# A change to a kernel

A Trainium2 kernel in raw Bass. Each change is traced through the code before it is run; then its result is given, and at the end why.

## The inputs

From the reference program:

~~~python
D_MODEL = 1024
BATCH = 1
SEQ = 512
DEPTH = 1
DEC_BATCH = 1
DEC_SEQ = 64
PAST_LEN = 512
CHUNK = 64
Q_BLOCK = 128
EPS = 1e-6
SSM_HEADS = 16
SSM_HEAD_DIM = 64
SSM_INNER = SSM_HEADS * SSM_HEAD_DIM
SSM_GROUPS = 2
SSM_STATE = 128
CONV_W = 4
CONV_DIM = SSM_INNER + 2 * SSM_GROUPS * SSM_STATE
SB_HEADS = 8
SB_HEAD_DIM = 64
SB_INNER = SB_HEADS * SB_HEAD_DIM
MEM_LEN = 256
MEM_HEADS = 4
MEM_HEAD_DIM = D_MODEL // MEM_HEADS
MOE_GROUPS = 4
EXPERTS_PER_GROUP = 4
N_EXPERTS = MOE_GROUPS * EXPERTS_PER_GROUP
TOP_K_INNER = 2
D_FF_EXPERT = 512
IN_SIZES = (SSM_INNER, CONV_DIM, SSM_HEADS, SB_INNER, SB_INNER, SB_INNER, D_MODEL, D_MODEL)
IN_COLS = sum(IN_SIZES)
kernel_name = "hybrid_ssd_stickbreak_hmoe_stream_step"
~~~

The reference program's inputs, by name, type and shape:

~~~text
x_prompt: float32 [1, 512, 1024]
x_sample: float32 [1, 64, 1024]
cache_sb_k: float32 [1, 1, 512, 8, 64]
cache_sb_v: float32 [1, 1, 512, 8, 64]
state_ssm: float32 [1, 1, 16, 64, 128]
state_conv: float32 [1, 1, 3, 1536]
cache_mem_k: float32 [1, 1, 256, 4, 256]
cache_mem_v: float32 [1, 1, 256, 4, 256]
mem_prompt: float32 [1, 256, 1024]
norm_mix: float32 [1, 1024]
w_in: float32 [1, 1024, 6160]
conv_w: float32 [1, 4, 1536]
conv_b: float32 [1, 1536]
dt_bias: float32 [1, 16]
a_log: float32 [1, 16]
d_skip: float32 [1, 16]
ssm_norm: float32 [1, 1024]
w_ssm_br: float32 [1, 1024, 1024]
w_sb_br: float32 [1, 512, 1024]
w_out: float32 [1, 1024, 1024]
norm_mem_q: float32 [1, 1024]
norm_mem_kv: float32 [1, 1024]
w_mem_q: float32 [1, 1024, 1024]
w_mem_kv: float32 [1, 1024, 2048]
w_mem_o: float32 [1, 1024, 1024]
norm_ffn: float32 [1, 1024]
w_group_router: float32 [1, 1024, 4]
w_expert_router: float32 [1, 1024, 16]
w_gate_e: float32 [1, 16, 1024, 512]
w_up_e: float32 [1, 16, 1024, 512]
w_down_e: float32 [1, 16, 512, 1024]
norm_final: float32 [1024]
~~~

## The kernel

This version passes the check below. Parts that the changes do not touch are left out, as marked.

~~~python
from contextlib import ExitStack
import numpy as np
import concourse.bass as bass
from concourse import mybir
F32 = mybir.dt.float32
F32R = mybir.dt.float32r
U32 = mybir.dt.uint32
BF16 = mybir.dt.bfloat16
ACT = mybir.ActivationFunctionType
ALU = mybir.AluOpType
AX = mybir.AxisListType
P = 128
D = 1024
KD = D // P
LP, LS = 512, 64
T = LP + LS
CH = [(0, 128), (128, 128), (256, 128), (384, 128), (512, 64)]
NC_ = len(CH)
PAST = 512
NH, HD, NS = 16, 64, 128
SBH = 8
MH, MHD, ML = 4, 256, 256
NE, FF, TOPG, EPG = 16, 512, 4, 4
CONV_C = 12
# ... lines 25 to 29 left out
C_Z, C_X, C_DT, C_Q, C_K, C_V, C_GS, C_GB = 0, 1024, 2560, 2576, 3088, 3600, 4112, 5136
# ... lines 31 to 75 left out
def encoder_step(nc, I, O):
    ctx = ExitStack()
    with ctx:
# ... lines 79 to 86 left out
        ps = ctx.enter_context(nc.psum_tensor("ps", [P, 8 * 512], F32))
        bank = lambda b, n=1: ps[:, b * 512:(b + n) * 512]
        def pair(b, np_=P):
            return bank(b, 2)[:np_].rearrange("p (h n) -> p h n", h=2)[:, :, 0:T // 2]
        def halves(ap):
            return ap.rearrange("p (h n) -> p h n", h=2)
# ... lines 93 to 96 left out
        HTH, HTH_F, HTH_END = A.guarded(KD, T)
        A.back(NC_ * D)
        HT, HT_F, HT_END = A.guarded(KD, T)
        IDENT = A.view(P)
# ... lines 101 to 112 left out
        HCOL = A.view(4)
# ... lines 114 to 149 left out
        LB = [A.view(1280) for _ in range(2)]
        ZSB.append(A.view(1280))
        A.back(base)
        LBH = [A.view(1280) for _ in range(2)]
# ... lines 154 to 159 left out
        ZS = A.view(KD, T)
# ... lines 161 to 163 left out
        UD, AD = A.view(T), A.view(T)
        TAIL = A.view(2, 3, CONV_C)
        TAILR = A.view(2, P)
# ... lines 167 to 173 left out
        HS = A.view(2, 2, 512)
# ... lines 175 to 180 left out
        CR, DR, TE, CD, WRW = (A.view(NC_, NH) for _ in range(5))
        H0R = A.view(8, P)
# ... lines 183 to 288 left out
        wh_ready, wl_ready = sem("wh_ready"), sem("wl_ready")
# ... lines 290 to 306 left out
        z_masked, sp_raw, lh_ready, ll_ready, s_psum, u_ready, w_ready, pv_psum, ysb_ready = (
            sem(n) for n in ("z_masked", "sp_raw", "lh_ready", "ll_ready", "s_psum", "u_ready", "w_ready", "pv_psum", "ysb_ready"))
        def cols(w, c0, n):
            return w.rearrange("(k p) n -> p k n", p=P)[:, :, c0:c0 + n]
        w_in = I["w_in"][0]
        tiles = []
        def add_tiles(w, c0, n, width=256):
            first = len(tiles)
            for c in range(0, n, width):
                tiles.append(([(0, cols(w, c0 + c, width))], width))
            return first
        W_K = add_tiles(w_in, C_K, 512)
# ... lines 319 to 326 stand in the diff
            tiles.append(([(0, cols(I["w_ssm_br"][0], c, P)), (8, cols(I["w_sb_br"][0], c, P))], P))
        W_O = add_tiles(I["w_out"][0], 0, D)
        W_KV = add_tiles(I["w_mem_kv"][0], 0, 2 * D)
        W_MQ = add_tiles(I["w_mem_q"][0], 0, D)
        W_MO = add_tiles(I["w_mem_o"][0], 0, D)
# ... lines 332 to 340 left out
        def w_hi(n):
            return r32(tile_view(HI[n % NHI] if n < W_MO + 2 else HI_MO[n - W_MO - 2], n))
        def w_lo(n):
            return r32(tile_view(RAW[n % NRAW], n))
        def split_high(act, n):
            if NHI <= n < W_MO + 2:
                act.wait_ge(*retire[n - NHI])
            act.wait_ge(ring_loaded[n % NRAW], landed[n])
            nc.scalar.copy(w_hi(n), tile_view(RAW[n % NRAW], n)).then_inc(wh_ready, 1)
        def split_low(dve, n):
            dve.wait_ge(wh_ready, n + 1)
            raw = tile_view(RAW[n % NRAW], n)
            nc.vector.tensor_tensor(r32(raw), raw, w_hi(n), ALU.subtract).then_inc(wl_ready, 1)
# ... lines 354 to 359 left out
        xb_psum, xr_ready, conv_done, xc_ready = (sem(n) for n in ("xb_psum", "xr_ready", "conv_done", "xc_ready"))
        zt_psum, zt_ready = sem("zt_psum"), sem("zt_ready")
        dt_psum = sem("dt_psum")
        dve_dt, act_dt = sem("dve_dt"), sem("act_dt")
        pads = sem("pads")
        tail_rows = sem("tail_rows")
        pre_psum, pre_dve, pre_act = sem("pre_psum"), sem("pre_dve"), sem("pre_act")
# ... lines 367 to 386 left out
        for first, count, psum, groups in ((W_K, 4, kv_psum, NC_), (W_Q, 2, q_psum, 2), (W_X, 6, xb_psum, 2),
                                           (W_Z, 4, zt_psum, 2), (W_DT, 1, dt_psum, 1), (W_O, 4, wo_psum, NC_),
# ... lines 389 to 391 left out
        for c in range(KD):
            retire[W_M + 2 * c] = (gb_psum, c + 1)
            retire[W_M + 2 * c + 1] = (sb_psum, c + 1) if c else (br_psum, 1)
# ... lines 395 to 424 left out
        def norm_stat(i, src, n, scratch):
# ... lines 426 to 430 left out
            nc.scalar.activation(RI[:n, sl], RL[:n, sl], ACT.Exp, scale=-0.5).then_inc(ri_ready, 1)
# ... lines 432 to 472 left out
        def row_index(dve, e0, e1):
            slots = bank(7)[:, 5 * e0:5 * e1].rearrange("p (e n) -> p e n", n=5)
            go(dve, nc.vector.tensor_copy(TMP2[:, 0, e0:e1], slots[:, :, 0]))
            nc.vector.scalar_tensor_tensor(out=IDX.bitcast(U32)[:, e0:e1], in0=TMP2[:, 0, e0:e1], scalar=float(P),
                                           in1=slots[:, :, 1], op0=ALU.mult, op1=ALU.add).then_inc(idx_ready, 1)
# ... lines 478 to 544 left out
        def gates_out(dve, e0, e1):
# ... lines 546 to 549 left out
            v.tensor_tensor(GATE[:, e0:e1], GATE2[:, e0:e1], slots[:, :, 4], ALU.add).then_inc(idx_ready, 1)
# ... lines 551 to 665 left out
        def expert_tiles(name, e):
            w = I[name][0, e].rearrange("(p k) f -> p k f", p=P)
            nk = w.shape[1] // 2
# ... lines 669 to 695 left out
        def expert_low(dve, t):
# ... lines 697 to 699 left out
            nc.vector.tensor_tensor(e_lo(t), e_raw(t), e_hi(t), ALU.subtract).then_inc(wl_ready, 1)
# ... lines 701 to 742 left out
        def half_rows(pe, t, b, gth, gtl, h):
            pe.wait_ge(wl_ready, len(tiles) + t + 1)
# ... lines 745 to 750 left out
        def half_down(pe, t, heth, hetl, h):
            pe.wait_ge(wl_ready, len(tiles) + t + 1)
# ... lines 753 to 801 left out
        def experts_act(act):
            def silu(e):
# ... lines 804 to 806 left out
                nc.scalar.activation(SG, bank(2), ACT.Silu).then_inc(sg_ready, 1)
# ... lines 808 to 947 left out
        def overflow_dve(e, j):
            dve = nc.vector
            dve.tensor_scalar(PC.unsqueeze(2), POSM[:, :, bass.ds(e, 1)], -float(P * j), None, ALU.add).then_inc(g_ready, 1)
# ... lines 951 to 957 left out
            dve.tensor_tensor(GATEO[:, 0:1], SLOTO[:, 2:3], SLOTO[:, 3:4], ALU.add).then_inc(idx_ready, 1)
            dve.wait_ge(idx_ready, 12 + nth(e, j, 4))
            dve.tensor_tensor(GATEO[:, 1:2], GATEO[:, 0:1], SLOTO[:, 4:5], ALU.add).then_inc(idx_ready, 1)
            dve.scalar_tensor_tensor(out=IDXO.bitcast(U32), in0=SLOTO[:, 0:1], scalar=float(P), in1=SLOTO[:, 1:2],
                                     op0=ALU.mult, op1=ALU.add).then_inc(idx_ready, 1)
# ... lines 963 to 969 left out
        def overflow_act(e, j):
            act = nc.scalar
            act.wait_ge(ew_used, ew(e, j, 0))
            act.activation(SG, bank(2), ACT.Silu).then_inc(sg_ready, 1)
# ... lines 974 to 1018 left out
        def add_rows(pool, rows, index, done):
            for i in range(2):
                for m, (t0, n) in enumerate(CH):
                    if i or done:
                        pool.wait_ge(rows_added[m], ROWS_BASE[m] + done + 16 * i)
                    pool.indirect_dma_start(X[:n, m, :], None, rows,
                                            bass.IndirectOffsetOnAxis(ap=index.bitcast(U32)[:n, i, m:m + 1], axis=0),
                                            compute_op=ALU.add).then_inc(rows_added[m], 16)
        def moe_act(act):
# ... lines 1028 to 1030 left out
            nc.scalar.activation(E4, E4, ACT.Exp).then_inc(route_exp, 1)
            nc.scalar.activation(EX, EX, ACT.Exp).then_inc(route_exp, 1)
# ... lines 1033 to 1040 left out
        def moe_dve(dve):
# ... lines 1042 to 1054 left out
            for m, (_, n) in enumerate(CH):
                dve.wait_ge(rows_added[m], ROWS_BASE[m] + 32)
                dve.wait_ge(sc_psum, m + 1)
                nc.vector.tensor_tensor(X[:n, m, :], X[:n, m, :], bank(SC_BANK[m], 2)[:n], ALU.add).then_inc(x3_ready, 1)
# ... lines 1059 to 1069 left out
        def _(sp):
# ... lines 1071 to 1075 left out
            def load(n):
                if n >= NRAW:
                    sp.wait_ge(*retire[n - NRAW])
                for k0, src in tiles[n][0]:
                    sp.dma_start(tile_view(RAW[n % NRAW], n)[:, k0:k0 + src.shape[1], :], src).then_inc(ring_loaded[n % NRAW], 16)
# ... lines 1081 to 1092 left out
            sp.wait_ge(ysb_ready, 5)
            sp.wait_ge(out_stored, 16 * KV_STORES)
            sp.dma_start(H0R, I["state_ssm"][0, 0].rearrange("h q n -> (h q) n").rearrange("(b p) n -> p b n", p=P)
# ... lines 1096 to 1112 left out
        def _(pool):
            for m in (IDENT, ):
# ... lines 1115 to 1120 left out
            for m, op, step, cm in ((IDENT, ALU.not_equal, -1, 1), (TSUF, ALU.is_ge, -1, 1),
                                    (TINC, ALU.is_ge, 1, -1), (TSTR, ALU.is_gt, 1, -1)):
                pool.affine_select(out=m, in_=m, compare_op=op, fill=1.0 if m is IDENT else 0.0, base=0,
                                   pattern=[[step, P]], channel_multiplier=cm).then_inc(consts, 1)
            pool.dma_start(CTXR[0:36, :], I["state_conv"][0, 0].rearrange("j (c p) -> (j c) p", p=P)).then_inc(wr_loaded, 16)
            for i, name in enumerate(("dt_bias", "a_log", "d_skip")):
                pool.dma_start(HCOL[0:NH, i:i + 1], I[name].rearrange("a h -> h a")).then_inc(wr_loaded, 16)
# ... lines 1128 to 1152 left out
            pool.wait_ge(ysb_ready, 5)
            pool.wait_ge(out_stored, 16 * KV_STORES)
            nc.gpsimd.memset(XC[:, :, T:TS], 0.0).then_inc(pads, 1)
            for s, name in ((0, "conv_prompt"), (1, "conv_sample")):
                pool.wait_ge(tail_rows, s + 1)
                out_dma(pool, O[name][0, 0].rearrange("j (c p) -> (j c) p", p=P), TAILR[0:36, s, :])
            pool.wait_ge(out_stored, 16 * stored[0])
            pool.wait_ge(dve_dt, 12)
            nc.gpsimd.memset(HS[:, 0], 0.0).then_inc(pads, 1)
            nc.gpsimd.memset(ZERO, 0.0).then_inc(pads, 1)
            pool.wait_ge(vec_ready, 5)
            for g in range(2):
                nc.gpsimd.tensor_tensor(DD[g], bc(IDENT.unsqueeze(1), [P, 4, P]),
                                        bc(DP[:, 4 * g:4 * g + 4].unsqueeze(2), [P, 4, P]), ALU.mult).then_inc(dd_ready, 1)
            for v in range(10):
                c, g = divmod(v, 2)
                if v == 0:
                    pool.wait_ge(xc_ready, CONV_C)
# ... lines 1171 to 1185 left out
                nc.scalar.copy(OT[:, 2 * h + dc, :], bank(4 + 2 * dc, 2)[:, 0:T]).then_inc(ot_ready, 1)
                act.wait_ge(ot_ready, 2 * h + dc + 1)
                act_high(OTH[:, 2 * h + dc, :], OT[:, 2 * h + dc, :])
        def act_ht(i):
# ... lines 1190 to 1195 stand in the diff
            nc.scalar.preload_act_table_set("natural_log_exp_and_others")
        @block.scalar
        def _(act):
            for name, r in (("norm_mix", 0), ("norm_mem_kv", 8), ("ssm_norm", 16), ("norm_mem_q", 24), ("norm_ffn", 32),
# ... lines 1200 to 1205 left out
            for i, (src, n) in enumerate(srcA):
                act.wait_ge(x_loaded[i] if i < NC_ else mem_loaded[i - NC_], 16)
                norm_stat(i, src, n, SQ)
                if i == 2:
                    split_high(act, 0)
                if 2 <= i < 5:
                    act_ht(i - 2)
                if i == 4:
                    act_ht(3)
                    act_ht(4)
                    split_high(act, 1)
            for i in range(20):
# ... lines 1218 to 1221 left out
                if m == 4:
                    split_high(act, t + 2)
            split_high(act, W_X)
            split_high(act, W_X + 1)
# ... lines 1226 to 1229 left out
            def softplus_log(u):
# ... lines 1231 to 1236 left out
                nc.scalar.activation(lb, lb, ACT.Exp, scale=-1.0).then_inc(z_exp, 1)
                act.wait_ge(z_exp, u + 1)
                nc.scalar.activation(lb, lb, ACT.Ln, bias=1.0).then_inc(l_ready, 1)
            for i in range(U_ + 3):
                if i >= 3:
                    act.wait_ge(u_ready, i - 2)
                    z = ZSB[(i - 3) % 6]
                    nc.scalar.activation(z, z, ACT.Exp).then_inc(w_ready, 1)
                if i < U_:
                    softplus_log(i)
            act.wait_ge(ysb_ready, 5)
            act.wait_ge(out_stored, 16 * KV_STORES)
            for i in range(CONV_C + 1):
                if i < CONV_C:
# ... lines 1251 to 1257 left out
                    nc.scalar.copy(XR[i % 3][:, 518:582], b[:, 512 + LP - h:512 + h]).then_inc(xr_ready, 1)
                    if i % 2:
                        split_high(act, W_X + 2 + i // 2)
                if i >= 1:
                    j = i - 1
# ... lines 1263 to 1273 stand in the diff
            act.wait_ge(act_dt, 1)
            nc.scalar.activation(AD[0:NH, :], AD[0:NH, :], ACT.Exp, scale=-1.0).then_inc(act_dt, 1)
# ... lines 1276 to 1286 stand in the diff
                if v >= 2:
                    act.wait_ge(intra_psum, v - 1)
                b = cum_banks(v)
                nc.scalar.activation(CE[v % 2], b, ACT.Exp).then_inc(ec_ready, 1)
                for h in range(8):
                    last = nc.scalar.activation(SEG[v % 2][:, h, :], b[:, h, :], ACT.Relu, scale=-1.0,
                                                bias=CR[:, c, 8 * g + h:8 * g + h + 1])
# ... lines 1294 to 1299 stand in the diff
            act.wait_ge(yz_done, 10)
            for i in range(KD):
                nc.scalar.activation(r32(ZSH[:, i, :]), ZS[:, i, :], ACT.Copy, scale=G_SSM[:, i:i + 1]).then_inc(ah_ready, 1)
                if i >= 2:
                    act.wait_ge(sq_sum, max(1, i - 2))
                nc.scalar.activation(SQT[i % 2], ZS[:, i, :], ACT.Square).then_inc(sq_ready, 1)
            def token_scale():
# ... lines 1307 to 1309 left out
                nc.scalar.activation(RB, RB, ACT.Exp, scale=-0.5).then_inc(rb_ready, 1)
            for c in range(KD):
# ... lines 1312 to 1314 left out
                nc.scalar.activation(halves(GS[c % 2]), pair(0), ACT.Sigmoid).then_inc(gs_ready, 1)
# ... lines 1316 to 1318 left out
                nc.scalar.activation(halves(GB[c % 2]), pair(2), ACT.Sigmoid).then_inc(gb_ready, 1)
                split_high(act, W_M + 2 * c + 2)
                if c == 0:
                    token_scale()
                if c < KD - 1:
                    split_high(act, W_M + 2 * c + 3)
# ... lines 1325 to 1330 left out
            for n in range(W_O + 1, W_KV + 2):
                split_high(act, n)
            for t in range(8):
# ... lines 1334 to 1336 left out
                split_high(act, W_KV + 2 + t)
# ... lines 1338 to 1341 left out
                if 2 <= t < NC_ + 2:
                    t0, n = CH[t - 2]
                    act.wait_ge(ht_ready, N_G + t - 1)
                    act_high(HTH2[:, :, t0:t0 + n], HT[:, :, t0:t0 + n])
            def query_out(j):
# ... lines 1347 to 1349 left out
                if j % 4 == 3:
                    split_high(act, W_MQ + 2 + j // 4)
            for j in range(4):
                query_out(j)
            for a in range(20):
# ... lines 1355 to 1359 left out
                nc.scalar.activation(PX[a % 2][:n, :], bank(a % 2)[:n, 0:ML], ACT.Exp, bias=NM[:n, a:a + 1],
# ... lines 1361 to 1366 left out
                if a in (9, 13):
                    split_high(act, W_MO + 2 + (a > 9))
# ... lines 1369 to 1376 left out
        def _(dve):
# ... lines 1378 to 1386 left out
            def tokens_low(m):
                t0, n = CH[m]
                act_low(dve, A_HT + m + 1, HT[:, :, t0:t0 + n], HTH[:, :, t0:t0 + n])
# ... lines 1390 to 1397 left out
            split_low(dve, 0)
# ... lines 1399 to 1410 left out
            split_low(dve, 1)
            scale(5)
            scale(6)
            split_low(dve, 2)
            gain(5)
            gain(6)
            for n in range(3, W_Q + 2):
                split_low(dve, n)
            for i in range(4):
                dve.wait_ge(q_psum, i + 1)
                nc.vector.tensor_scalar(halves(QT[:, i, :]), pair(2 * (i % 2)), HD ** -0.5, None,
                                        ALU.mult).then_inc(q_ready, 1)
                if i % 2:
                    split_low(dve, W_X + i // 2)
# ... lines 1425 to 1431 left out
            def log_sum(u):
                dve.wait_ge(l_ready, u + 1)
                nc.vector.scalar_tensor_tensor(out=LB[u % 2], in0=ZSB[u % 6], scalar=0.0, in1=LB[u % 2],
                                               op0=ALU.max, op1=ALU.add).then_inc(sp_raw, 1)
            def log_low(u):
                dve.wait_ge(lh_ready, u + 1)
                for k0, k1 in ((0, 896), (1024, 1280)) if u < SBH else ((0, 1280), ):
                    last = nc.vector.tensor_tensor(r32(LB[u % 2])[:, k0:k1], LB[u % 2][:, k0:k1], r32(LBH[u % 2])[:, k0:k1],
# ... lines 1440 to 1444 left out
            def ysb_out(g):
                if g < 4:
                    dve.wait_ge(pv_psum, 2 * (g + 1))
                    nc.vector.tensor_copy(YSBT[:, g, 0:LP], bank(6 + g % 2)).then_inc(ysb_ready, 1)
                else:
                    dve.wait_ge(pv_psum, U_)
                    nc.vector.tensor_copy(YSBT[:, :, LP:T],
                                          bank(6 + g % 2)[:, 0:256].rearrange("p (h t) -> p h t", h=4)).then_inc(ysb_ready, 1)
# ... lines 1453 to 1472 left out
            nc.vector.tensor_copy(SELP[0:NH], bc(IDENT[0:NH, 0:NH].unsqueeze(2), [NH, NH, HD])).then_inc(vec_ready, 1)
            for i in range(CONV_C):
# ... lines 1475 to 1479 left out
                dve.wait_ge(xr_ready, i + 1)
                dve.wait_ge(conv_step, 4 * i + 1)
                nc.vector.tensor_copy(TAIL[:, 0, :, i:i + 1], xr[:, 512:515].unsqueeze(2))
                nc.vector.tensor_copy(TAIL[:, 1, :, i:i + 1], xr[:, 579:582].unsqueeze(2))
                nc.vector.tensor_scalar(cv[:, 0:579], xr[:, 0:579], CW[:, 0, i:i + 1], CB[:, i:i + 1],
                                        ALU.mult, ALU.add).then_inc(conv_step, 1)
                for j in range(1, 4):
                    dve.wait_ge(conv_step, 4 * i + 1 + j)
                    o = nc.vector.scalar_tensor_tensor(out=cv[:, 0:579], in0=xr[:, j:j + 579],
                                                       scalar=CW[:, j, i:i + 1], in1=cv[:, 0:579],
                                                       op0=ALU.mult, op1=ALU.add)
# ... lines 1491 to 1498 stand in the diff
            dve.wait_ge(dp_psum, 1)
# ... lines 1500 to 1512 stand in the diff
            dve.wait_ge(act_dt, 4)
            dve.wait_ge(dve_dt, 4)
            nc.vector.tensor_scalar(DTA[0:NH, :], DTT[0:NH, :], HCOL[0:NH, 3:4], -1.0, ALU.mult, ALU.mult).then_inc(dve_dt, 1)
            dve.wait_ge(dve_dt, 5)
            nc.vector.tensor_tensor_scan(CUM[0:NH, :], RST[0:NH, :], DTA[0:NH, :], 0.0, ALU.mult, ALU.add).then_inc(dve_dt, 1)
            dve.wait_ge(dve_dt, 6)
            last_cum = CUM[0:NH, :].rearrange("p (c t) -> p c t", t=P)[:, :, P - 1:P]
            nc.vector.tensor_tensor(DIAG[0:NH], bc(IDENT[0:NH, 0:NH].unsqueeze(1), [NH, NC_, NH]),
                                    bc(last_cum, [NH, NC_, NH]), ALU.mult).then_inc(dve_dt, 1)
            nc.vector.tensor_copy(CUM3[0:NH, :], CUM[0:NH, :]).then_inc(dve_dt, 1)
            dve.wait_ge(dve_dt, 8)
            nc.vector.tensor_tensor(DTA[32:32 + NH, :], CUM[0:NH, :], CUM3[0:NH, :], ALU.subtract).then_inc(dve_dt, 1)
            dve.wait_ge(dve_dt, 9)
            nc.vector.tensor_copy(CUM3[32:32 + NH, :], DTA[32:32 + NH, :]).then_inc(dve_dt, 1)
            dve.wait_ge(dve_dt, 10)
# ... lines 1528 to 1545 stand in the diff
                if v >= 2:
                    dve.wait_ge(st_psum, v - 1)
                    dve.wait_ge(intra_psum, v - 1)
                nc.vector.tensor_copy(BROW[v % 2], bank(0)[:, 0:P])
# ... lines 1550 to 1556 left out
            for v in range(10):
                c, g = divmod(v, 2)
                sq = 0 if c < 4 else 1
                dve.wait_ge(e_ready, v + 1)
                dve.wait_ge(sx_done, v + 1)
                nc.vector.tensor_tensor(SEG[v % 2], SEG[v % 2], bc(CBM[v % 2].unsqueeze(1), [P, 8, P]),
# ... lines 1563 to 1572 stand in the diff
                hs = HS[:, sq, g, :].rearrange("p (h q) -> p h q", h=8)
                nc.vector.tensor_tensor(hs, hs, bc(CD[:, c, 8 * g:8 * g + 8].unsqueeze(2), [P, 8, HD]),
                                        ALU.mult).then_inc(h_dec, 1)
                dve.wait_ge(st_psum, v + 1)
                dve.wait_ge(h_dec, v + 1)
                nc.vector.tensor_tensor(HS[:, sq, g, :], HS[:, sq, g, :], bank(6), ALU.add).then_inc(h_ready, 1)
# ... lines 1579 to 1583 left out
            for i in range(KD):
                dve.wait_ge(ah_ready, A_ZS + i + 1)
                dve.wait_ge(sq_ready, i + 1)
                nc.vector.scalar_tensor_tensor(out=r32(ZS[:, i, :]), in0=ZS[:, i, :], scalar=G_SSM[:, i:i + 1],
                                               in1=r32(ZSH[:, i, :]), op0=ALU.mult, op1=ALU.subtract).then_inc(al_ready, 1)
                if i >= 1:
                    if i >= 2:
                        dve.wait_ge(sq_sum, i - 1)
                    nc.vector.tensor_tensor(RB, SQT[0] if i == 1 else RB, SQT[i % 2], ALU.add).then_inc(sq_sum, 1)
# ... lines 1593 to 1595 left out
            for c in range(KD):
                dve.wait_ge(gs_ready, c + 1)
                nc.vector.tensor_tensor(GS[c % 2], GS[c % 2], RB, ALU.mult).then_inc(gs_scaled, 1)
                split_low(dve, W_M + 2 * c + 2)
# ... lines 1600 to 1603 left out
                nc.vector.tensor_tensor(halves(M1[c % 2]), pair(4), halves(GS[c % 2]), ALU.mult).then_inc(m1_done, 1)
                dve.wait_ge(sb_psum, c + 1)
                dve.wait_ge(gb_ready, c + 1)
                nc.vector.tensor_tensor(halves(MG[:, c, :]), pair(6), halves(GB[c % 2]), ALU.mult).then_inc(m2_done, 1)
                dve.wait_ge(m1_done, c + 1)
                dve.wait_ge(m2_done, c + 1)
                nc.vector.tensor_tensor(MG[:, c, :], MG[:, c, :], M1[c % 2], ALU.add).then_inc(mg_ready, 1)
                if c < KD - 1:
                    split_low(dve, W_M + 2 * c + 3)
                act_low(dve, A_MG + c + 1, MG[:, c, :], MGH[:, c, :])
            def add_last(dve, xv, b, count, done):
                nc.vector.tensor_tensor(xv, xv, bank(b)[0:LS, 0:256], ALU.add).then_inc(half_added, 1)
                dve.wait_ge(half_added, count)
                nc.vector.tensor_tensor(xv, xv, bank(b)[LS:, 0:256], ALU.add).then_inc(done, 1)
            def add_rows(psum, done, split):
                for i in range(4 * NC_):
# ... lines 1620 to 1625 left out
                    if m < NC_ - 1:
                        nc.vector.tensor_tensor(xv, xv, bank(i % 4)[:n, 0:256], ALU.add).then_inc(done, 1)
                    else:
                        add_last(dve, xv, i % 4, t + 1, done)
                    if m == NC_ - 1:
                        split_low(dve, split[t])
# ... lines 1632 to 1634 left out
            split_low(dve, W_O + 1)
            add_rows(wo_psum, x1_ready, [W_O + 2, W_O + 3, W_KV, W_KV + 1])
            for t in range(8):
                split_low(dve, W_KV + 2 + t)
# ... lines 1639 to 1641 left out
                if 1 <= t < NC_ + 1:
                    t0, n = CH[t - 1]
                    norm_gain(dve, N_G + t - 1, G_MQ, n, 4, HT[:, :, t0:t0 + n])
                if 2 <= t < NC_ + 2:
                    t0, n = CH[t - 2]
                    act_low(dve, A_HT2 + t - 1, HT[:, :, t0:t0 + n], HTH2[:, :, t0:t0 + n])
# ... lines 1648 to 1653 left out
            split_low(dve, W_MQ + 2)
# ... lines 1655 to 1668 left out
            for a in range(20):
                n = CH[a % 5][1]
                if a in (2, 5, 7, 11, 15):
                    split_low(dve, W_MQ + 3 + (2, 5, 7, 11, 15).index(a))
# ... lines 1673 to 1694 left out
            def ffn_gain(m):
                t0, n = CH[m]
                dve.wait_ge(tp_psum, N_I + m + 1)
                nc.vector.tensor_copy(HT[:, :, t0:t0 + n], norm_banks(N_I + m, 4)[:, :, 0:n]).then_inc(ht_ready, 1)
            for m, (_, n) in enumerate(CH):
                for t in range(4):
                    dve.wait_ge(mo_psum, 4 * m + t + 1)
                    xv = X[:n, m, 256 * t:256 * (t + 1)]
                    if m < NC_ - 1:
                        nc.vector.tensor_tensor(xv, xv, bank((4 * m + t) % 3)[:n, 0:256], ALU.add).then_inc(x2_ready, 1)
# ... lines 1705 to 1714 left out
            ffn_gain(NC_ - 1)
            moe_dve(dve)
        def passes(out, parts):
            for k, ((sh, sl), (mh, ml)) in enumerate(parts):
                for j, (a, b) in enumerate(((sh, mh), (sh, ml), (sl, mh))):
                    last = nc.tensor.matmul(out, a, b, start=(k == 0 and j == 0), stop=(k == len(parts) - 1 and j == 2))
            return last
        def tproj(b, n, c, high, low, nk=KD, k0=0):
            for h in range(2):
                t = slice(h * (T // 2), (h + 1) * (T // 2))
                last = passes(bank(b + h)[:, 0:T // 2], [((w_hi(n)[:, k0 + k, c:c + P], w_lo(n)[:, k0 + k, c:c + P]),
                                     (r32(high[:, k, t]), r32(low[:, k, t]))) for k in range(nk)])
            return last
        def rproj(b, n, m, high, low):
            st = lambda flat, k: r32(flat[:, k * T + m * P:k * T + m * P + P])
            return passes(bank(b)[:, 0:256], [((st(high, k), st(low, k)), (w_hi(n)[:, k, :], w_lo(n)[:, k, :]))
                                              for k in range(KD)])
        def rproj_last(b, n, high_low):
            for k in range(KD):
                both = lambda: nc.tensor.matmul(bank(b)[:, 0:256], r32(high_low[:, k, :]), w_hi(n)[:, k, :],
# ... lines 1735 to 1737 left out
                nc.tensor.matmul(bank(b)[0:LS, 0:256], r32(high_low[:, k, 0:LS]), w_lo(n)[:, k, :], start=False, stop=False)
# ... lines 1739 to 1742 left out
        def _(pe):
# ... lines 1744 to 1748 left out
            nc.tensor.transpose(bank(7)[:, 0:100], VEC[0:100, :], IDENT[0:100, 0:100]).then_inc(vec_psum, 1)
# ... lines 1750 to 1752 left out
            nc.tensor.transpose(bank(6)[:, 128:164], CTXR[0:36, :], IDENT[0:36, 0:36]).then_inc(vec_psum, 1)
            for i in range(20):
# ... lines 1755 to 1762 left out
                if m == 0:
                    pe.wait_ge(wl_ready, t + 1)
# ... lines 1765 to 1769 left out
            for i in range(4):
                if i % 2 == 0:
                    pe.wait_ge(wl_ready, W_Q + i // 2 + 1)
# ... lines 1773 to 1776 left out
                tproj(2 * (i % 2), W_Q + i // 2, (i % 2) * P, HTH, HT).then_inc(q_psum, 1)
            pe.wait_ge(kv_rows, 20)
            pe.wait_ge(past_loaded, 32)
            for b in range(9):
# ... lines 1781 to 1783 left out
                for h in range(4):
                    last = nc.tensor.transpose(bank(4 + b % 4)[:, h * P:(h + 1) * P], rows[:, h * P:(h + 1) * P], IDENT)
# ... lines 1786 to 1808 left out
            def sums(u):
# ... lines 1810 to 1812 left out
                nk = 4 if u < SBH else 5
                high, low = r32(LBH[u % 2]), r32(LB[u % 2])
                for kc in range(nk):
                    o, n = keycols(u, kc)
                    for j in range(kc, nk):
                        oj, nj = keycols(u, j)
                        out = ps[:, 1536 + o + n - nj:1536 + o + n]
                        if nj == P:
                            last = nc.tensor.matmul(out, TSUF if j == kc else ONES, LB[u % 2][:, oj:oj + nj],
                                                    start=(j == kc), stop=(j == nk - 1))
                        else:
                            m = TSUF_R if j == kc else ONES_R
                            nc.tensor.matmul(out, m, high[:, oj:oj + nj], start=(j == kc), stop=False)
                            last = nc.tensor.matmul(out, m, low[:, oj:oj + nj], start=False, stop=(j == nk - 1))
                last.then_inc(s_psum, 1)
            def values(u):
                pe.wait_ge(w_ready, u + 2)
                g = u // 2
                if g >= 2:
                    pe.wait_ge(ysb_ready, g - 1)
# ... lines 1833 to 1857 left out
            for i in range(CONV_C):
                if i % 2 == 0:
                    pe.wait_ge(wl_ready, W_X + i // 2 + 1)
                if i == 0:
                    pe.wait_ge(z_copied, U_)
                    pe.wait_ge(u_ready, U_)
# ... lines 1864 to 1877 stand in the diff
                last = nc.tensor.matmul(bank(7)[:, 240 + j:241 + j], SELP[0:NH, 2 * j:2 * j + 2, :].rearrange("p a b -> p (a b)"),
                                        HCOL[0:NH, 2:3], start=True, stop=True)
# ... lines 1880 to 1896 stand in the diff
                nc.tensor.transpose(bank(7)[:, 16 * c:16 * c + 16], CUM[0:NH, c * P:(c + 1) * P], IDENT[0:NH, 0:NH])
# ... lines 1898 to 1903 stand in the diff
            pe.wait_ge(act_dt, 4)
            pe.wait_ge(pads, 2)
            pe.wait_ge(tail_rows, 2)
            def ssd_first(v):
# ... lines 1908 to 1911 left out
                for j in range(4):
                    nc.tensor.transpose(bank(7)[:, j * P:(j + 1) * P], XC[:, 4 * g + j, tk], IDENT)
                nc.tensor.transpose(bank(0)[:, 0:P], XC[:, 8 + g, tk], IDENT)
# ... lines 1915 to 1917 left out
                elif v == 0:
                    pe.wait_ge(dve_dt, 12)
# ... lines 1920 to 1923 left out
            def ssd_second(v):
                c, g = divmod(v, 2)
                sq = 0 if c < 4 else 1
                tk = slice(c * P, (c + 1) * P)
                out = lambda h: bank(3)[64 * (h % 2):64 * (h % 2) + 64, (h // 2) * P:(h // 2 + 1) * P]
                if v >= 1:
                    pe.wait_ge(yz_done, v)
# ... lines 1931 to 1936 stand in the diff
                pe.wait_ge(ce_ready, v + 1)
                for h in range(8):
                    nc.tensor.matmul(out(h), HS[:, sq, g, h * HD:(h + 1) * HD], CE[v % 2][:, h, :], start=False, stop=False)
                pe.wait_ge(sx_done, v + 1)
                if v >= 1:
                    pe.wait_ge(h_ready, v)
                nc.tensor.matmul(bank(6), BROW[v % 2], XW[v % 2], start=True, stop=True).then_inc(st_psum, 1)
                pe.wait_ge(m_ready, v + 1)
                for h in range(8):
                    last = nc.tensor.matmul(out(h), XD[v % 2][:, h * HD:(h + 1) * HD], SEG[v % 2][:, h, :],
# ... lines 1947 to 1952 stand in the diff
                ssd_second(v)
            pe.wait_ge(seg_done, 10)
            pe.wait_ge(sx_done, 10)
            for s in range(2):
                pe.wait_ge(h_ready, 8 + 2 * s)
                for b in range(8):
                    last = nc.tensor.transpose(bank(4 + 2 * s, 2)[:, b * P:(b + 1) * P],
                                               HS[:, s].rearrange("p g n -> p (g n)")[:, b * P:(b + 1) * P], IDENT)
# ... lines 1961 to 1966 left out
            for c in range(KD):
                na, nb = W_M + 2 * c, W_M + 2 * c + 1
                pe.wait_ge(wl_ready, na + 1)
# ... lines 1970 to 1972 left out
                tproj(0, na, 0, HTH, HT).then_inc(gs_psum, 1)
# ... lines 1974 to 1977 left out
                tproj(2, na, 0, HTH, HT, k0=KD).then_inc(gb_psum, 1)
                pe.wait_ge(wl_ready, nb + 1)
                if c:
                    pe.wait_ge(m1_done, c)
                    tproj(4, nb, 0, ZSH, ZS).then_inc(br_psum, 1)
                    pe.wait_ge(m2_done, c)
                    tproj(6, nb, 0, YSBTH, YSBT, nk=4, k0=KD).then_inc(sb_psum, 1)
                else:
                    pe.wait_ge(so_rows, 2)
                    pe.wait_ge(al_ready, A_YSB + 1)
                    tproj(6, nb, 0, YSBTH, YSBT, nk=4, k0=KD).then_inc(sb_psum, 1)
                    squares_sum()
                    pe.wait_ge(al_ready, A_ZS + KD)
                    tproj(4, nb, 0, ZSH, ZS).then_inc(br_psum, 1)
            pe.wait_ge(al_ready, A_MG + KD)
            for i in range(4 * NC_):
                t, m = divmod(i, NC_)
                if m == 0:
                    pe.wait_ge(wl_ready, W_O + t + 1)
# ... lines 1997 to 2005 left out
            for i in range(16):
                t, m = divmod(i, 2)
                if m == 0:
                    pe.wait_ge(wl_ready, W_KV + t + 1)
# ... lines 2010 to 2012 left out
                passes(bank(i % 4)[:, 0:256], [((r32(MTH[:, k, m * P:(m + 1) * P]), r32(MT[:, k, m * P:(m + 1) * P])),
                                                (w_hi(n)[:, k, :], w_lo(n)[:, k, :])) for k in range(KD)]).then_inc(mkv_psum, 1)
# ... lines 2015 to 2019 left out
            for b in range(4):
# ... lines 2021 to 2024 left out
                for c in range(KD):
                    last = nc.tensor.transpose(bank(2 * (b % 2), 2)[:, c * P:(c + 1) * P], src[:, c * P:(c + 1) * P], IDENT)
                last.then_inc(km_psum, 1)
            pe.wait_ge(al_ready, A_HT2 + NC_)
            def query_half(j):
                i, h = divmod(j, 2)
                if j % 4 == 0:
                    pe.wait_ge(wl_ready, W_MQ + j // 4 + 1)
# ... lines 2033 to 2035 left out
                passes(bank(4 + j % 4)[:, 0:T // 2], [((w_hi(n)[:, k, c:c + P], w_lo(n)[:, k, c:c + P]),
                                                       (r32(HTH2[:, k, t]), r32(HT[:, k, t]))) for k in range(KD)]).then_inc(q_psum, 1)
# ... lines 2038 to 2087 left out
            for i in range(4 * NC_):
                m, t = divmod(i, 4)
                if m == 0:
                    pe.wait_ge(wl_ready, W_MO + t + 1)
# ... lines 2092 to 2128 left out
~~~

## The check

Each version is built for the chip and then run in the instruction-level simulator with its race detector on. The run must end, and the outputs must be finite and agree with the reference within bounds. A version can fail by a data race, a semaphore race, a deadlock, NaN or inf, wrong values, a read of memory that it has not written, or a refusal by the build. The simulator fills memory that was never written with NaN and refuses most reads of bytes that still belong to an earlier tile.

## Change 1, to the kernel above

~~~diff
--- before.py
+++ after.py
@@ -319,8 +319,8 @@
         W_V = add_tiles(w_in, C_V, 512)
         W_Q = add_tiles(w_in, C_Q, 512)
         W_X = add_tiles(w_in, C_X, CONV_C * P)
+        W_DT = add_tiles(w_in, C_DT, P, P)
         W_Z = add_tiles(w_in, C_Z, D)
-        W_DT = add_tiles(w_in, C_DT, P, P)
         W_M = len(tiles)
         for c in range(0, D, P):
             tiles.append(([(0, cols(w_in, C_GS + c, P)), (8, cols(w_in, C_GB + c, P))], P))
@@ -1190,6 +1190,7 @@
             t0, n = CH[i]
             nc.scalar.wait_ge(ht_ready, i + 1)
             act_high(HTH[:, :, t0:t0 + n], HT[:, :, t0:t0 + n])
+        Z_BANK = (3, 5)
         def cum_banks(v):
             return bank(1 if v % 2 == 0 else 4, 2).rearrange("p (h t) -> p h t", h=8)
         def exp_and_ln():
@@ -1263,11 +1264,6 @@
                     act.wait_ge(conv_done, j + 1)
                     nc.scalar.activation(XC[:, j, 0:LP], CV[j % 2][:, 0:512], ACT.Silu)
                     nc.scalar.activation(XC[:, j, LP:T], CV[j % 2][:, 515:579], ACT.Silu).then_inc(xc_ready, 1)
-            for i in range(KD):
-                act.wait_ge(zt_psum, i + 1)
-                nc.scalar.activation(halves(ZS[:, i, :]), pair(2 * (i % 2)), ACT.Silu).then_inc(zt_ready, 1)
-                if i % 2:
-                    split_high(act, W_Z + 2 + i // 2)
             exp_and_ln()
             act.wait_ge(dve_dt, 1)
             nc.scalar.activation(AD[0:NH, :], UD[0:NH, :], ACT.Abs).then_inc(act_dt, 1)
@@ -1276,11 +1272,19 @@
             act.wait_ge(act_dt, 2)
             nc.scalar.activation(AD[0:NH, :], AD[0:NH, :], ACT.Ln, bias=1.0).then_inc(act_dt, 1)
             nc.scalar.activation(HCOL[0:NH, 3:4], HCOL[0:NH, 1:2], ACT.Exp).then_inc(act_dt, 1)
-            split_high(act, W_M + 1)
-            act.wait_ge(pre_dve, 4)
-            nc.scalar.activation(TE, TE, ACT.Exp).then_inc(pre_act, 1)
-            act.wait_ge(pre_psum, 2)
-            nc.scalar.activation(CD, bank(7)[:, 160:240].rearrange("p (c h) -> p c h", c=NC_), ACT.Exp).then_inc(pre_act, 1)
+            split_high(act, W_Z + 1)
+            def z_out(i):
+                act.wait_ge(zt_psum, i + 1)
+                nc.scalar.activation(halves(ZS[:, i, :]), pair(Z_BANK[i % 2]), ACT.Silu).then_inc(zt_ready, 1)
+            for i in range(KD - 1):
+                z_out(i)
+                if i in (1, 3, 5):
+                    split_high(act, W_Z + 2 + i // 2)
+                if i == 4:
+                    act.wait_ge(pre_dve, 4)
+                    nc.scalar.activation(TE, TE, ACT.Exp).then_inc(pre_act, 1)
+                    act.wait_ge(pre_psum, 2)
+                    nc.scalar.activation(CD, bank(7)[:, 160:240].rearrange("p (c h) -> p c h", c=NC_), ACT.Exp).then_inc(pre_act, 1)
             for v in range(10):
                 c, g = divmod(v, 2)
                 act.wait_ge(cumb_psum, v + 1)
@@ -1294,6 +1298,10 @@
                 last.then_inc(seg_done, 1)
                 act.wait_ge(seg_done, v + 1)
                 nc.scalar.activation(SEG[v % 2], SEG[v % 2], ACT.Exp, scale=-1.0).then_inc(e_ready, 1)
+                if v == 0:
+                    z_out(KD - 1)
+                if v == 2:
+                    split_high(act, W_M + 1)
             act.wait_ge(intra_psum, 10)
             act_high(YSBTH, YSBT)
             act.wait_ge(so_psum, 2)
@@ -1491,8 +1499,8 @@
                     o.then_inc(conv_step if j < 3 else conv_done, 1)
                 if i % 2:
                     split_low(dve, W_X + 2 + i // 2)
-            for n in range(W_Z + 2, W_M + 1):
-                split_low(dve, n)
+            dve.wait_ge(dt_psum, 1)
+            nc.vector.tensor_scalar(halves(UD[0:NH, :]), pair(0, NH), HCOL[0:NH, 0:1], None, ALU.add).then_inc(dve_dt, 1)
             dve.wait_ge(vec_ready, 3)
             for r in (0, 32, 64):
                 nc.vector.tensor_copy(SEL3[r:r + NH, :], IDENT[r:r + NH, r:r + NH])
@@ -1500,13 +1508,12 @@
             nc.vector.tensor_copy(DP, bank(7)[:, 240:248]).then_inc(vec_ready, 1)
             for s in range(2):
                 dve.wait_ge(dp_psum, 3)
-                nc.vector.tensor_copy(TAILR[0:36, s, :], bank(6)[0:36, P * s:P * (s + 1)]).then_inc(tail_rows, 1)
-            dve.wait_ge(dt_psum, 1)
-            nc.vector.tensor_scalar(halves(UD[0:NH, :]), pair(0, NH), HCOL[0:NH, 0:1], None, ALU.add).then_inc(dve_dt, 1)
+                nc.vector.tensor_copy(TAILR[0:36, s, :], bank(2)[0:36, P * s:P * (s + 1)]).then_inc(tail_rows, 1)
             nc.vector.memset(DTT[0:NH, T:TS], 0.0)
             nc.vector.memset(RST[0:NH, :], 1.0).then_inc(dve_dt, 1)
             dve.wait_ge(dve_dt, 2)
             nc.vector.memset(RST[0:NH, :].rearrange("p (c t) -> p c t", t=P)[:, :, 0:1], 0.0).then_inc(dve_dt, 1)
+            split_low(dve, W_Z + 1)
             dve.wait_ge(act_dt, 3)
             nc.vector.scalar_tensor_tensor(out=DTT[0:NH, 0:T], in0=UD[0:NH, :], scalar=0.0, in1=AD[0:NH, :],
                                            op0=ALU.max, op1=ALU.add).then_inc(dve_dt, 1)
@@ -1528,18 +1535,21 @@
             nc.vector.tensor_tensor(RST[64:64 + NH, :], DTA[32:32 + NH, :], CUM3[32:32 + NH, :], ALU.subtract).then_inc(dve_dt, 1)
             dve.wait_ge(dve_dt, 11)
             nc.vector.tensor_copy(CUM3[64:64 + NH, :], RST[64:64 + NH, :]).then_inc(dve_dt, 1)
+            split_low(dve, W_Z + 2)
             dve.wait_ge(pre_psum, 2)
             p7 = lambda a: bank(7)[:, a:a + 80].rearrange("p (c h) -> p c h", c=NC_)
             nc.vector.tensor_copy(CR, p7(0)).then_inc(pre_dve, 1)
             nc.vector.tensor_copy(DR, p7(80)).then_inc(pre_dve, 1)
             dve.wait_ge(pre_psum, 1)
             dve.wait_ge(pads, 2)
-            nc.vector.tensor_copy(HS[:, 1], bank(1, 2).rearrange("p (g n) -> p g n", g=2)).then_inc(pre_dve, 1)
+            nc.vector.tensor_copy(HS[:, 1], bank(0, 2).rearrange("p (g n) -> p g n", g=2)).then_inc(pre_dve, 1)
             dve.wait_ge(pre_dve, 3)
             nc.vector.tensor_tensor(TE, p7(160), CR, ALU.subtract).then_inc(pre_dve, 1)
+            split_low(dve, W_Z + 3)
             dve.wait_ge(pre_act, 2)
             nc.vector.tensor_tensor(WRW, DR, TE, ALU.mult).then_inc(pre_dve, 1)
             dve.wait_ge(pre_dve, 5)
+            split_low(dve, W_M)
             def xdt(v):
                 c, g = divmod(v, 2)
                 dve.wait_ge(ssd_tr, v + 1)
@@ -1563,10 +1573,12 @@
                                         ALU.mult).then_inc(m_ready, 1)
                 if v < 9:
                     xdt(v + 1)
-                if v == 0:
+                if v == 4:
                     split_low(dve, W_M + 1)
                 dve.wait_ge(intra_psum, v + 1)
                 n = CH[c][1]
+                if v == 1:
+                    dve.wait_ge(zt_ready, KD)
                 zv = ZS[:, 4 * g:4 * g + 4, c * P:c * P + n]
                 nc.vector.tensor_tensor(zv, zv, bank(3).rearrange("p (j t) -> p j t", j=4)[:, :, 0:n],
                                         ALU.mult).then_inc(yz_done, 1)
@@ -1864,14 +1876,20 @@
                 if i >= 2:
                     pe.wait_ge(xr_ready, i - 1)
                 tproj(2 * (i % 2), W_X + i // 2, (i % 2) * P, HTH, HT).then_inc(xb_psum, 1)
-            for i in range(KD):
+            pe.wait_ge(wl_ready, W_DT + 1)
+            pe.wait_ge(xr_ready, CONV_C - 1)
+            tproj(0, W_DT, 0, HTH, HT).then_inc(dt_psum, 1)
+            def z_rows(i):
                 if i % 2 == 0:
                     pe.wait_ge(wl_ready, W_Z + i // 2 + 1)
-                if i < 2:
-                    pe.wait_ge(xr_ready, CONV_C - 1 + i)
-                else:
+                if i == 0:
+                    pe.wait_ge(xr_ready, CONV_C)
+                if i == 1:
+                    pe.wait_ge(ysb_ready, 5)
+                if i >= 2:
                     pe.wait_ge(zt_ready, i - 1)
-                tproj(2 * (i % 2), W_Z + i // 2, (i % 2) * P, HTH, HT).then_inc(zt_psum, 1)
+                tproj(Z_BANK[i % 2], W_Z + i // 2, (i % 2) * P, HTH, HT).then_inc(zt_psum, 1)
+            z_rows(0)
             pe.wait_ge(vec_ready, 4)
             pe.wait_ge(ysb_ready, 5)
             for j in range(8):
@@ -1880,17 +1898,15 @@
             last.then_inc(dp_psum, 1)
             pe.wait_ge(conv_done, CONV_C)
             for s in range(2):
-                nc.tensor.transpose(bank(6)[0:36, P * s:P * (s + 1)], TAIL[:, s].rearrange("p j c -> p (j c)"),
+                nc.tensor.transpose(bank(2)[0:36, P * s:P * (s + 1)], TAIL[:, s].rearrange("p j c -> p (j c)"),
                                     IDENT).then_inc(dp_psum, 1)
-            pe.wait_ge(wl_ready, W_DT + 1)
-            pe.wait_ge(zt_ready, 7)
-            tproj(0, W_DT, 0, HTH, HT).then_inc(dt_psum, 1)
             pe.wait_ge(state_loaded, 16)
             pe.wait_ge(dve_dt, 1)
-            pe.wait_ge(zt_ready, 8)
             for b in range(8):
-                last = nc.tensor.transpose(bank(1, 2)[:, b * P:(b + 1) * P], H0R[:, b, :], IDENT)
+                last = nc.tensor.transpose(bank(0, 2)[:, b * P:(b + 1) * P], H0R[:, b, :], IDENT)
             last.then_inc(pre_psum, 1)
+            z_rows(1)
+            z_rows(2)
             pe.wait_ge(dve_dt, 7)
             pe.wait_ge(vec_ready, 5)
             for c in range(NC_):
@@ -1898,6 +1914,8 @@
                 nc.tensor.transpose(bank(7)[:, 80 + 16 * c:96 + 16 * c], DTT[0:NH, c * P:(c + 1) * P], IDENT[0:NH, 0:NH])
             nc.tensor.matmul(bank(7)[:, 160:240], ONES[0:NH, :], DIAG[0:NH].rearrange("p c h -> p (c h)"),
                              start=True, stop=True).then_inc(pre_psum, 1)
+            for i in range(3, KD - 1):
+                z_rows(i)
             pe.wait_ge(pre_dve, 4)
             pe.wait_ge(pre_act, 2)
             pe.wait_ge(xc_ready, CONV_C)
@@ -1931,6 +1949,7 @@
                 else:
                     pe.wait_ge(dd_ready, 2)
                     pe.wait_ge(pads, 3)
+                    pe.wait_ge(zt_ready, KD)
                 nc.tensor.matmul(bank(3), ZERO[:, 0:P], ZERO, start=True, stop=False)
                 for j in range(4):
                     nc.tensor.matmul(bank(3)[:, j * P:(j + 1) * P], DD[g][:, j, :], XC[:, 4 * g + j, tk], start=False, stop=False)
@@ -1947,6 +1966,8 @@
                                             start=False, stop=(h >= 6))
                 last.then_inc(intra_psum, 1)
             ssd_first(0)
+            z_rows(KD - 1)
+            pe.wait_ge(zt_ready, KD - 1)
             for v in range(10):
                 if v + 1 < 10:
                     ssd_first(v + 1)
~~~

### Trace

1. Hunks in order, no judgement.
- Tiles: `W_DT` moves in front of `W_Z`. K, V and Q take 2 tiles each and X takes 6, so `W_X`=6..11, `W_DT`=12, `W_Z`=13..16, `W_M`=17.
- `Z_BANK = (3, 5)`: even z outputs go to banks 3,4 and odd ones to banks 5,6.
- ScalarE: the z loop leaves its place before `exp_and_ln()`. `z_out(0..6)` now follows the dt work, with TE and CD at i=4. `z_out(7)` follows v=0 of the ssd loop, and `split_high(W_M+1)` sits at v=2.
- VectorE: UD moves up; TAILR is read from bank 2; `HS[:, 1]` is read from banks 0,1; the low splits of tiles 14..17 are scattered; tile 18 is at v=4; a `zt_ready` wait is added at v=1.
- TensorE: dt comes first, then `z_rows(0)`, DP, the tails into bank 2, H0R into banks 0,1, `z_rows(1)`, `z_rows(2)`, the bank 7 work, `z_rows(3..6)`, `ssd_first(0)`, `z_rows(7)`, a wait `zt_ready >= 7`, then the loop. `ssd_second(0)` gains `zt_ready >= KD`.

2. Are tiles split in index order, as the counts of `wh_ready` and `wl_ready` need? High: conv i=1,3,..,11 gives 8..13, then `W_Z+1`=14, then i=1,3,5 gives 15, 16, 17, then v=2 gives 18. Low: 8..13, then 14, 15, 16, 17, then 18. No number is skipped or repeated.

3. Do the splits block on ring retirement? `NHI` and `NRAW` are in omitted lines. With the tightest depth of two, tile 14 needs `dt_psum` 1, which is implied by `dve_dt` 1. Tile 15 needs `zt_psum` 2, met by `z_out(1)`. Tile 16 needs 4, tile 17 needs 6, and tile 18 needs 8, which `z_out(7)` at v=0 has awaited before v=2. High splits are consistent. The position of the SP loads relative to the H0R load is also in omitted lines, and TensorE now waits for `state_loaded` with only `zt_psum` 1 given; that cannot be settled here.

4. Is there a cycle around the dt chain? VectorE gives `dve_dt` 1, 2, 3, then `split_low(14)` waits `wh_ready` 15. ScalarE needs only `dve_dt` 1 for Abs, Exp, Ln and the HCOL Exp before `split_high(14)`, so it arrives. VectorE proceeds to `dve_dt` 12, and `split_low(15)` needs `z_out(1)`, hence `z_rows(1)`, which TensorE runs after H0R and `dve_dt` 1. `z_rows(2)` needs `wl_ready` 15, already given. TensorE then takes `dve_dt` 7 and issues `pre_psum` 2.

5. A middle part: `z_rows(4)` needs `wl_ready` 16 and `zt_ready` 3. `z_rows(6)` needs `wl_ready` 17, which VectorE gives after `pre_dve` 4. `z_out(4)` precedes ScalarE's `pre_dve` 4 wait, and `pre_dve` 4 needs only `pre_psum` 2, `pads` 2 and tile 15. Pool's `pads` 2 needs `dve_dt` 12, given before `split_low(15)`. No cycle appears in the printed lines.

6. Banks 0,1: dt waits `xr_ready >= CONV_C - 1` = 11, which covers the i=10 projection in that pair. H0R overwrites dt only after `dve_dt` 1, the UD read. The next users, bank 0 and cum bank 1 of v=0, come after `pe.wait_ge(pre_dve, 4)`, past the HS copy. Ordered.

7. Bank 2: the tail transposes follow `xr_ready` 12 and `conv_done` 12. The TAILR reads are closed by `pe.wait_ge(tail_rows, 2)` before `ssd_first(0)` writes banks 1,2. Bank 7: VectorE finishes its reads at `pre_dve` 4, then ScalarE reads for CD, and TensorE waits `pre_act` 2. The two readers do not meet in that bank.

8. First z outputs. z0 writes banks 3,4 after `xr_ready` 12; the earlier sums at `ps[:, 1536...]` are closed by the `u_ready, U_` wait. z1 writes banks 5,6 after `ysb_ready` 5. For i>=2, `zt_ready >= i-1` protects reuse of the same pair two steps back. z6 goes to banks 3,4 after `zt_ready` 5.

9. Last trip: z7. `Z_BANK[7 % 2]` = 5, so `tproj` writes banks 5 and 6, 288 columns each, after `zt_ready` 6. Its neighbour `ssd_first(0)` uses cum banks 1,2, plus 0 and 7 in the printed lines. No overlap there.

10. What follows z7 on TensorE? `pe.wait_ge(zt_ready, KD - 1)` is 7, which means `z_out(6)` has read banks 3,4. The loop at v=0 then calls `ssd_first(1)`. `cum_banks(1)` is `bank(4, 2)`, banks 4 and 5, all 1024 columns. Is the ScalarE read of z7 in bank 5 finished by then? That read is `z_out(7)`, signalling `zt_ready` 8, and the first TensorE wait for 8 is in `ssd_second(0)`, issued after `ssd_first(1)`.

11. Could an omitted wait in `ssd_first(1)` supply the order? The cum matmuls themselves are in omitted lines, but ScalarE waits `cumb_psum >= v + 1`, and `elif v == 0: pe.wait_ge(dve_dt, 12)` places their input wait in `ssd_first`. On ScalarE `z_out(7)` comes after `e_ready` 1. Signals up to `ec_ready` 1, `seg_done` 1 or `e_ready` 1 precede it. VectorE's `xdt(0)` and its v=0 multiply need at most `e_ready` 1, and its own `zt_ready` 8 wait is at v=1. ScalarE's next signals, for v=1, need `cumb_psum` 2, the product of the matmuls in question. Only `zt_ready` 8 itself could order the read before the write, and `ssd_first` is outside the diff, written when all z work had ended earlier.

12. So TensorE may write cum(1) into bank 5 while, or before, ScalarE reads z7 there. ScalarE still has one Exp, eight Relu and one Exp for v=0 ahead of that read, so the write is likely early. The PSUM page of the Trainium skill says two engines on one bank and quadrant at once collide, and that software must guard by bank. Program order on TensorE does not hold back ScalarE's read.

13. Remaining places: bank 3 in `ssd_second(0)` waits `zt_ready` 8, and bank 6's state matmul comes after that. ZS at v=0 is safe through `intra_psum` 1, and at v=1 through the added wait. ZS operands and PSUM reads by ScalarE are legal.

14. Weighing: the wait for 7 covers bank 4 but not bank 5, whose z7 read is unordered with the cum matmuls of v=1. The omitted SP load order leaves a lesser chance of a hang earlier. Wrong values in ZS chunk 7 would be a consequence, but the race detector should speak first. The forecast is a data race on PSUM bank 5.

Verdict before the run: it fails with a data race (chance of passing: 5 in 100).

### Result

The version failed with a data race.

~~~text
PsumBankConflict: PSUM bank conflict (core 0): Activation READ(ps) and the earlier PE WRITE(ps) both use PSUM bank 5, partitions 0-31, and nothing orders them: the earlier instruction is PE instruction #2163 and engine Activation is only synchronized with PE instructions through #2149.
Prior Instruction I-7200 :  PE Matmult out=[dt.float32@ps_set+2944:[[4096, 128], [1, 128]]] in=[dt.bfloat16@buf88_138_set:[[640, 80], [1, 128]], dt.bfloat16@buf89_139_set+15:[[16, 80], [0, 128]]] start_tensor_calc=True stop_tensor_calc=True tile_size=(128, 128) tile_position=(0, 0)  update:S[cumb_psum]++1
Current Instruction I-1752 : ACT Activation wait:S[zt_psum]>=8 out=[dt.float32@buf61_111_set+4032:[[4608, 128], [1, 576]]] in=[dt.float32@ps_set+2560:[[4096, 128], [512, 2], [1, 288]], 0, 1, 0] func=ActivationFunctionType.Silu  update:S[zt_ready]++1
~~~

## Trying a fix

Steps 10 to 12 found it: PE Matmult I-7200 writes bank 5 (`ps_set+2944`), unordered with Activation I-1752, z7's Silu read that raises `zt_ready` to 8. `pe.wait_ge(zt_ready, KD - 1)` stops at 7. Counting all `KD` there precedes `ssd_first(1)`, covering both cum banks.

~~~diff
--- before.py
+++ after.py
@@ -1968,5 +1968,5 @@
             ssd_first(0)
             z_rows(KD - 1)
-            pe.wait_ge(zt_ready, KD - 1)
+            pe.wait_ge(zt_ready, KD)
             for v in range(10):
                 if v + 1 < 10:
~~~

With the wait at 8, the z7 read precedes every write of `ssd_first(1)`. The new risk is a deadlock, but ScalarE reaches `z_out(7)` with `cumb_psum` 1 and `zt_psum` 8, both issued before the wait. The later wait in `ssd_second(0)` becomes redundant and harmless. Left-out lines of the tile loads, or a fault after the first ssd trip, remain a lesser risk. Chance of passing: 86 in 100.

The patched version passed the check.

The pass confirms the order that was missing and shows no second fault under this check; the patched version was not run on a chip. The patch cures the fault and keeps the rearrangement. It gives up an overlap: the whole of `ssd_first(1)`, its bank 0 and 7 transposes included, now follows ScalarE's v=0 work. The claim that `cumb_psum` 1 is issued before the wait rests on left-out lines.

## Why change 1 failed

Before one engine rewrites a PSUM bank that another engine reads in the same quadrant, the last read there must be ordered ahead of the write, by a wait that counts the reader's own increment or one that can come only after it. Engines share no program order, so issuing z7 first on TensorE does not put ScalarE's read of z7 ahead of TensorE's next write to bank 5.

A chip would be exposed too: the Trainium skill's PSUM page says that such collisions raise an error and give readers wrong data, and a full overwrite would lose the half of z7 in bank 5.

In the passing kernel, z used banks 0 to 3, and `pe.wait_ge(zt_ready, 8)` preceded `ssd_first(0)` and the loop after it on TensorE.

The trace in hindsight. Steps 9 to 12 decided it, and they hold. Step 3 assumed a ring depth of two, since `NHI` and `NRAW` are left out, and left the SP load order open. The run reached the z7 read, so no hang came before it, and the patched version ran to its end. Step 11 inferred the cum matmuls of `ssd_first` from left-out lines; the message's Matmult, which raises `cumb_psum`, bears that out.

To carry over. When work is moved next to a loop that prefetches its next trip, list the banks of that next trip and check, for every one of them and not just for one, that its last read is ordered ahead of the first write to it.
